# Hybrid layer: ALiBi attention and gated linear recurrence, then gated feed-forward

A Trainium2 kernel in Tile, and a series of changes to it. Each change is traced through the code, then its result is given.

The kernel streams 292 weight pieces of [128, 4, 512], each split into high and low float32r halves, and multiplies them with activations that are split in the same way. Piece n is handled at step `now[0]` == n: its matmuls are issued first, then `run_due()` issues the due tasks sorted by time and queue order, with at most one PE task per step. The pieces are q, k and v (0 to 47), `ga` (48 to 63), `pa` (64 to 79), four bands of `xr`, `yr` and `gl` (80 to 127), `pl` (128 to 143), `wo` (144 to 159), `fg` and `fu` (160 to 247) and `fd` (248 to 291). Tiles in `arena` and `tmp` share one slot per tag, and accumulators occupy three two-bank PSUM slots. The framework adds a wait wherever a read follows a write of the same bytes in code order, so what matters is the step at which each task is issued.

## The inputs

The reference program's inputs, by name, type and shape:

~~~text
x: float32 [1, 256, 2048]
norm1_w: float32 [1, 2048]
w_in: float32 [1, 2048, 14336]
q_norm_w: float32 [1, 128]
k_norm_w: float32 [1, 128]
conv_w: float32 [1, 4, 2048]
conv_b: float32 [1, 2048]
w_rg_a: float32 [1, 16, 128, 128]
b_rg_a: float32 [1, 2048]
w_rg_x: float32 [1, 16, 128, 128]
b_rg_x: float32 [1, 2048]
lru_lambda: float32 [1, 2048]
w_proj_attn: float32 [1, 2048, 2048]
w_proj_lru: float32 [1, 2048, 2048]
w_out: float32 [1, 2048, 2048]
norm2_w: float32 [1, 2048]
w_ffn_gate: float32 [1, 2048, 5632]
w_ffn_up: float32 [1, 2048, 5632]
w_ffn_down: float32 [1, 5632, 2048]
~~~

## The kernel

This version passes the check below.

~~~python
import math
from contextlib import ExitStack
import numpy as np
import concourse.bass as bass
import concourse.tile as tile
from concourse import mybir
from concourse._compat import with_exitstack
F32 = mybir.dt.float32
F32R = mybir.dt.float32r
AF = mybir.ActivationFunctionType
OP = mybir.AluOpType
AX = mybir.AxisListType
P = 128
D = 2048
T = 256
H = 16
HD = 128
DFF = 5632
EPS = 1e-6
CB = 512
KT = 4
NB = D // CB
NF = DFF // CB
SCALE = HD ** -0.5
MASKED = 1e30
V_N1, V_N2, V_CW, V_CB, V_BA, V_BX, V_LAM = 0, 16, 32, 96, 112, 128, 144
V_QN, V_KN = 160, 161
NV = 162
@with_exitstack
def layer(ctx: ExitStack, tc: tile.TileContext, x, xT, vecs, w_in, w_rg_a, w_rg_x,
          w_pa, w_pl, w_out, w_g, w_u, w_d, out):
    nc = tc.nc
    pe, act, dve, pool, sync = nc.tensor, nc.scalar, nc.vector, nc.gpsimd, nc.sync
    const = ctx.enter_context(tc.tile_pool(name="const", bufs=1))
    wp = ctx.enter_context(tc.tile_pool(name="wp", bufs=1))
    arena = ctx.enter_context(tc.tile_pool(name="arena", bufs=1))
    tmp = ctx.enter_context(tc.tile_pool(name="tmp", bufs=1))
    small = ctx.enter_context(tc.tile_pool(name="small", bufs=2))
    dram = ctx.enter_context(tc.tile_pool(name="dram", bufs=1, space=bass.MemoryType.DRAM))
    psum = ctx.enter_context(tc.tile_pool(name="psum", bufs=2, space=bass.MemoryType.PSUM))
    ctx.enter_context(tc.manual_schedule())
    x_rows = x.rearrange("(h p) n -> p h n", p=P)
    xT_rows = xT.rearrange("(k p) t -> p k t", p=P)
    out_rows = out.rearrange("(k p) t -> p k t", p=P)
    pieces = []
    def block_pieces(w, col, nk):
        for k in range(0, nk, KT):
            pieces.append((w, k, col))
    plan = []
    def block(kind, j, w, col, nk):
        plan.append((kind, j, len(pieces), nk // KT))
        block_pieces(w, col, nk)
    for b in range(NB):
        for n, kind in enumerate("qkv"):
            block(kind, b, w_in, n * D + b * CB, D // P)
    for j in range(NB):
        block("ga", j, w_in, 5 * D + j * CB, D // P)
    for j in range(NB):
        block("pa", j, w_pa, j * CB, D // P)
    for b in range(NB):
        block("xr", b, w_in, 3 * D + b * CB, D // P)
        block("yr", b, w_in, 4 * D + b * CB, D // P)
        block("gl", b, w_in, 6 * D + b * CB, D // P)
    for j in range(NB):
        block("pl", j, w_pl, j * CB, D // P)
    for j in range(NB):
        block("wo", j, w_out, j * CB, D // P)
    for j in range(NF):
        block("fg", j, w_g, j * CB, D // P)
        block("fu", j, w_u, j * CB, D // P)
    for j in range(NB):
        block("fd", j, w_d, j * CB, DFF // P)
    raw, parts = {}, {}
    def load(n):
        if n >= len(pieces):
            return
        w, k, c = pieces[n]
        raw[n] = wp.tile([P, KT, CB], F32, name="w_raw", bufs=3)
        src = w[k * P:(k + KT) * P, c:c + CB].rearrange("(k p) n -> p k n", p=P)
        return src if n == 0 else sync.dma_start(raw[n], src)
    def halves_of(r, hi, lo):
        act.activation(hi, r, AF.Copy)
        dve.tensor_tensor(lo, r, hi.bitcast(F32), op=OP.subtract)
    def split(n, step=2):
        if n >= len(pieces):
            return
        parts[n] = []
        for s in range(2):
            r = raw[n][:, 2 * s:2 * s + 2, :]
            hi = wp.tile([P, 2, CB], F32R, name="w_hi", bufs=4)
            lo = wp.tile([P, 2, CB], F32R, name="w_lo", bufs=4)
            parts[n].append((hi, lo))
            if step == 2:
                halves_of(r, hi, lo)
        if step == 2:
            del raw[n]
    first = const.tile([P, 1], F32, name="first")
    dve.memset(first, 1.0)
    act.activation(first, first, AF.Copy, scale=first)
    vec = const.tile([P, NV], F32, name="vec")
    sync.dma_start(vec, vecs)
    def v(base, k=0):
        return vec[:, base + k:base + k + 1]
    def act_block(tag, name):
        return arena.tile([P, 2, KT, T], F32R, name=name, tag=tag)
    hT = [act_block(f"h{c}", "hT") for c in range(NB)]
    xc = [tmp.tile([P, KT, T], F32, name="xc", tag=f"t{c}") for c in range(NB)]
    def load_x(c):
        sync.dma_start(xc[c], xT_rows[:, c * KT:(c + 1) * KT, :])
    def scaled_part(dst, src, base, c, k):
        s = v(base, c * KT + k)
        act.activation(dst[:, 0, k, :], src[:, k, :], AF.Copy, scale=s)
        dve.scalar_tensor_tensor(dst[:, 1, k, :], src[:, k, :], s, dst[:, 0, k, :].bitcast(F32),
                                 op0=OP.mult, op1=OP.subtract)
    def scaled_parts(dst, src, base, c):
        for k in range(KT):
            scaled_part(dst, src, base, c, k)
    src0 = load(0)
    for k in range(KT):
        sync.dma_start(xc[0][:, k], xT_rows[:, k, :])
        sync.dma_start(raw[0][:, k], src0[:, k])
    load_x(1)
    load(1)
    load_x(2)
    load(2)
    load_x(3)
    split(0, 1)
    for k in range(KT):
        scaled_part(hT[0], xc[0], V_N1, 0, k)
        hi, lo = parts[0][k // 2]
        halves_of(raw[0][:, k], hi[:, k % 2], lo[:, k % 2])
    del raw[0]
    ones = const.tile([P, P], F32, name="ones")
    ident = const.tile([P, P], F32, name="ident")
    dist = const.tile([P, 3 * P], F32, name="dist")
    mhalf = const.tile([P, 16], F32, name="mhalf")
    pool.memset(ones, 1.0)
    pool.memset(mhalf, -0.5)
    pool.affine_select(ident, ones, pattern=[[-1, P]], base=0, channel_multiplier=1,
                       compare_op=OP.is_equal, fill=0.0)
    pool.iota(dist[:, :P], pattern=[[-1, P]], base=0, channel_multiplier=1,
              allow_small_or_imprecise_dtypes=True)
    pool.iota(dist[:, P:], pattern=[[-1, 2 * P]], base=P, channel_multiplier=1,
              allow_small_or_imprecise_dtypes=True)
    pool.affine_select(dist[:, :P], dist[:, :P], pattern=[[-1, P]], base=0, channel_multiplier=1,
                       compare_op=OP.is_ge, fill=MASKED)
    pool.affine_select(dist[:, P:], dist[:, P:], pattern=[[-1, 2 * P]], base=P, channel_multiplier=1,
                       compare_op=OP.is_ge, fill=MASKED)
    def rsqrt_mean(name, ss, n, width, where=small):
        r = where.tile([P, width], F32, name=name)
        pool.tensor_scalar(r, ss, 1.0 / n, EPS, op0=OP.mult, op1=OP.add)
        pool.tensor_tensor(r, r, mhalf[:, :width], op=OP.pow)
        return r
    st = {}
    def rows_of(r):
        box = const.tile([P, T], F32, name="rb")
        def on_pe():
            t = aux()
            for h in range(2):
                pe.transpose(t[:, h * P:(h + 1) * P], r[:, h:h + 1].to_broadcast([P, P]), ident)
            later(1, lambda: act.activation(box, t[:, :T], AF.Copy))
        later(1, on_pe, True)
        return box
    def square(c, src, tags, name):
        if c == 0:
            st["sq"] = feat_tile(tags[0], "sq", tags[2])
            act.activation(st["sq"], src, AF.Square)
        else:
            q = feat_tile(tags[1], "sqj", tags[2])
            act.activation(q, src, AF.Square)
            dve.tensor_tensor(st["sq"], st["sq"], q, op=OP.add)
        if c == NB - 1:
            norm(name)
    def norm(name):
        sq = st["sq"]
        dve.tensor_tensor(sq[:, 0:2], sq[:, 0:2], sq[:, 2:4], op=OP.add)
        dve.tensor_tensor(sq[:, 0], sq[:, 0], sq[:, 1], op=OP.add)
        def sums():
            t = aux()
            for h in range(2):
                pe.matmul(t[:, h:h + 1], sq[:, 0, h * P:(h + 1) * P], ones[:, 0:1], start=True, stop=True,
                          skip_group_check=True)
            def after():
                ss = const.tile([P, 2], F32, name="ss" + name)
                act.activation(ss, t[:, 0:2], AF.Copy)
                st["rstd" + name] = rsqrt_mean("rstd" + name, ss, D, 2, const)
                st["rb" + name] = rows_of(st["rstd" + name])
            later(1, after)
        later(1, sums, True)
    cpos = const.tile([P, 16], F32, name="cpos")
    cneg = const.tile([P, 16], F32, name="cneg")
    def softplus_consts():
        lam = vec[:, V_LAM:V_LAM + 16]
        a, e, z, z2, q = (const.tile([P, 16], F32, name=f"sp{i}") for i in range(5))
        dve.tensor_scalar(a, lam, -1.0, None, op0=OP.mult)
        dve.tensor_tensor(e, a, lam, op=OP.max)
        act.activation(e, e, AF.Exp, scale=-1.0)
        dve.tensor_scalar(z, e, 2.0, None, op0=OP.add)
        dve.reciprocal(z, z)
        dve.tensor_tensor(z, z, e, op=OP.mult)
        dve.tensor_tensor(z2, z, z, op=OP.mult)
        dve.tensor_scalar(q, z2, 1.0 / 19, None, op0=OP.mult)
        for n in (17, 15, 13, 11, 9, 7, 5, 3):
            dve.scalar_tensor_tensor(q, q, 1.0 / n, z2, op0=OP.add, op1=OP.mult)
        dve.scalar_tensor_tensor(q, q, 1.0, z, op0=OP.add, op1=OP.mult)
        dve.tensor_scalar(a, a, 0.0, None, op0=OP.max)
        dve.scalar_tensor_tensor(a, q, 2.0, a, op0=OP.mult, op1=OP.add)
        dve.tensor_scalar(cpos, a, 8.0, None, op0=OP.mult)
        dve.tensor_scalar(cneg, a, -8.0, None, op0=OP.mult)
    tasks = []
    now = [0]
    order = [0]
    def later(delay, fn, on_pe=False):
        order[0] += 1
        tasks.append((now[0] + delay, order[0], on_pe, fn))
    def run_due():
        due = sorted(t for t in tasks if t[0] <= now[0] and not t[2])
        for t in due:
            tasks.remove(t)
            t[3]()
        due = sorted(t for t in tasks if t[0] <= now[0] and t[2])
        if due:
            tasks.remove(due[0])
            due[0][3]()
    def aux():
        return psum.tile([P, 2 * CB], F32, name="aux", tag="aux", bufs=1)
    def transposed(src):
        t = aux()
        tv = t.rearrange("p (k h t) -> p k h t", k=KT, h=2)
        for k in range(KT):
            for h in range(2):
                pe.transpose(tv[:, k, h, :], src[:, h, k * P:(k + 1) * P], ident)
        return t
    def parts_of(dst, src):
        act.activation(dst[:, 0], src, AF.Copy)
        later(1, lambda: dve.tensor_tensor(dst[:, 1], src, dst[:, 0].bitcast(F32), op=OP.subtract))
    def gather(acc, dst, then):
        def half(g):
            d = dst[:, 2 * g:2 * g + 2]
            act.activation(d, acc[g][:, :, 1, :], AF.Copy)
            dve.tensor_tensor(d, acc[g][:, :, 0, :], d, op=OP.add)
        later(0, lambda: half(0))
        later(1, lambda: (half(1), then()))
    def half_tile(tag, name, pool_=None, **kw):
        return (pool_ or tmp).tile([P, 2, CB], F32, name=name, tag=tag, **kw)
    def rows(r):
        return r[:, None, :].to_broadcast([P, KT, T])
    def feat(t):
        return t.rearrange("p (k t) -> p k t", k=KT)
    def feat_tile(tag, name, pool_=None):
        return (pool_ or tmp).tile([P, KT, T], F32, name=name, tag=tag)
    attT, lruT, merged, h2T, mid = [], [], [], [], []
    heads = {}
    def qk_done(kind, b, acc):
        def evac():
            s = half_tile("t0" if kind == "q" else "t1", kind + "s")
            for h in range(2):
                act.activation(s[:, h], acc[:, h], AF.Copy, scale=st["rstd1"][:, h:h + 1])
            sq = half_tile("m8", "sq", arena)
            dve.tensor_tensor(sq, s, s, op=OP.mult)
            ss = small.tile([P, 8], F32, name="ss")
            dve.tensor_reduce(ss, sq.rearrange("p h (n d) -> p (h n) d", d=HD), axis=AX.X, op=OP.add)
            r = rsqrt_mean("rq", ss, HD, 8)
            def scale():
                sv = s.rearrange("p h (n d) -> p (h n) d", d=HD)
                dve.tensor_tensor(sv, sv, r[:, :, None].to_broadcast([P, 8, HD]), op=OP.mult)
                def on_pe():
                    t = transposed(s)
                    def after():
                        d = arena.tile([P, KT, T], F32, name=kind + "T", tag="m4" if kind == "q" else "m5")
                        act.activation(d.rearrange("p k t -> p (k t)"), t, AF.Copy,
                                       scale=v(V_QN if kind == "q" else V_KN))
                        heads[kind, b] = d
                        if kind == "k":
                            scores(b)
                    later(1, after)
                later(1, on_pe, True)
            later(1, scale)
        later(3 if kind == "q" and b == 0 else 1, evac)
    def v_done(b, acc):
        def evac():
            s = half_tile(f"m{9 + b % 2}", "vs", arena)
            for h in range(2):
                act.activation(s[:, h], acc[:, h], AF.Copy, scale=st["rstd1"][:, h:h + 1])
            heads["v", b] = s
        later(1, evac)
    def scores(b):
        box = {}
        def on_pe(pair):
            qT, kT = heads["q", b], heads["k", b]
            t = aux().rearrange("p (a n) -> p a n", a=2)
            for a in range(2):
                hd = 2 * pair + a
                pe.matmul(t[:, a, :P], qT[:, hd, :P], kT[:, hd, :P], start=True, stop=True)
                pe.matmul(t[:, a, P:3 * P], qT[:, hd, P:], kT[:, hd, :], start=True, stop=True,
                          skip_group_check=True)
            def after():
                if pair == 0:
                    box["z"] = arena.tile([P, KT, 3 * P], F32, name="z", tag="m6")
                z = box["z"]
                for a in range(2):
                    hd = 2 * pair + a
                    slope = 2.0 ** (-8.0 * (KT * b + hd + 1) / H)
                    dve.scalar_tensor_tensor(z[:, hd], dist, -slope / SCALE, t[:, a, :3 * P],
                                             op0=OP.mult, op1=OP.add)
                if pair == 1:
                    mx = small.tile([P, 2, KT], F32, name="mx")
                    dve.tensor_reduce(mx[:, 0], z[:, :, :P], axis=AX.X, op=OP.max)
                    dve.tensor_reduce(mx[:, 1], z[:, :, P:], axis=AX.X, op=OP.max)
                    dve.tensor_scalar(mx, mx, -SCALE, None, op0=OP.mult)
                    later(1, lambda: exps(z, mx))
            later(1, after)
        def exps(z, mx):
            sums = small.tile([P, 2, KT], F32, name="sums")
            for hd in range(KT):
                for h, sl in ((0, slice(0, P)), (1, slice(P, 3 * P))):
                    act.activation(z[:, hd, sl], z[:, hd, sl], AF.Exp, bias=mx[:, h, hd:hd + 1],
                                   scale=SCALE, accum_out=sums[:, h, hd:hd + 1])
            later(1, lambda: normal(z, sums))
        def normal(z, sums):
            dve.reciprocal(sums, sums)
            for hd in range(KT):
                for h, sl in ((0, slice(0, P)), (1, slice(P, 3 * P))):
                    dve.tensor_scalar(z[:, hd, sl], z[:, hd, sl], sums[:, h, hd:hd + 1], None, op0=OP.mult)
            later(1, lambda: turn(z, 0), True)
            later(1, lambda: turn(z, 1), True)
        def turn(z, pair):
            t = aux().rearrange("p (a n) -> p a n", a=2)
            for a in range(2):
                hd = 2 * pair + a
                pe.transpose(t[:, a, :P], z[:, hd, :P], ident)
                pe.transpose(t[:, a, P:2 * P], z[:, hd, P:2 * P], ident)
                pe.transpose(t[:, a, 2 * P:3 * P], z[:, hd, 2 * P:], ident)
            def after():
                if pair == 0:
                    box["pT"] = arena.tile([P, KT, 3 * P], F32, name="pT", tag="m7")
                act.activation(box["pT"][:, 2 * pair:2 * pair + 2], t[:, :, :3 * P], AF.Copy)
                if pair == 1:
                    later(0, values, True)
            later(1, after)
        def values():
            pT, vs = box["pT"], heads["v", b]
            t = aux()
            tv = t.rearrange("p (k t) -> p k t", k=KT)
            for hd in range(KT):
                c = slice(hd * HD, (hd + 1) * HD)
                pe.matmul(tv[:, hd, :], vs[:, 0, c], pT[:, hd, :T], start=True, stop=False,
                          skip_group_check=True)
                pe.matmul(tv[:, hd, P:], vs[:, 1, c], pT[:, hd, T:], start=False, stop=True,
                          skip_group_check=True)
            def after():
                d = act_block(f"m{b}", "attT")
                parts_of(d, tv)
                attT.append(d)
            later(1, after)
        later(1, lambda: on_pe(0), True)
        later(1, lambda: on_pe(1), True)
    sg = {}
    def gate_of(s, delay=1):
        dve.tensor_tensor(s, s, rows(st["rb1"]), op=OP.mult)
        later(delay, lambda: act.activation(s, s, AF.Sigmoid))
    def ga_done(j, acc):
        if j % 2 == 0:
            sg["pair"] = arena.tile([P, 2, KT, T], F32, name="s", tag=f"m{8 + j // 2}")
        sg[j] = sg["pair"][:, j % 2]
        gather(acc, sg[j], lambda: gate_of(sg[j]))
    def pa_done(j, acc):
        t = feat_tile(f"t{j % 2}", "pa")
        gather(acc, t, lambda: dve.tensor_tensor(sg[j], t, sg[j], op=OP.mult))
    def gl_done(j, acc):
        if j < 2:
            s = (lru["u"], lru["h"])[j][:, 1]
        else:
            s = feat_tile(f"t{2 + j}", "sl")
        sg["l", j] = s
        gather(acc, s, lambda: gate_of(s, 2))
    def pl_done(j, acc):
        t = feat_tile(f"t{j % 2}", "pl")
        def then():
            dve.tensor_tensor(t, t, sg["l", j], op=OP.mult)
            dve.tensor_tensor(t, t, sg[j], op=OP.add)
            merged.append(act_block(f"m{j}", "merged"))
            later(1, lambda: parts_of(merged[j], t))
        gather(acc, t, then)
    lru = {}
    def xr_done(b, acc):
        wg = tmp.tile([P, 2, KT, P], F32, name="wg", tag=f"t{b % 2}")
        for i, w in enumerate((w_rg_a, w_rg_x)):
            sync.dma_start(wg[:, i], w[KT * b:KT * b + KT].rearrange("n c d -> c n d"))
        if b == 0:
            lru["u"] = arena.tile([P, 2, KT, T], F32, name="u", tag="m0")
            lru["h"] = arena.tile([P, 2, KT, T], F32, name="hs", tag="m10")
        u, hs = lru["u"][:, 0], lru["h"][:, 0]
        xp = arena.tile([P, KT, T + 4], F32, name="xp", tag="m3")
        dve.memset(xp[:, :, 0:3], 0.0)
        xv = xp[:, :, 3:T + 3]
        def scaled():
            dve.tensor_tensor(xv, xv, rows(st["rb1"]), op=OP.mult)
            conv(0)
            later(1, lambda: conv(1))
        def conv(g):
            for n in (2 * g, 2 * g + 1):
                f = KT * b + n
                dve.tensor_scalar(u[:, n], xp[:, n, 0:T], v(V_CW, f), v(V_CB, f), op0=OP.mult, op1=OP.add)
                for k in range(1, 4):
                    dve.scalar_tensor_tensor(u[:, n], xp[:, n, k:k + T], v(V_CW + 16 * k, f), u[:, n],
                                             op0=OP.mult, op1=OP.add)
            if g == 1:
                later(1, lambda: gate(0), True)
                later(1, lambda: gate(1), True)
        def gate(i):
            t = aux()
            for n in range(KT):
                pe.matmul(t[:, n * T:(n + 1) * T], wg[:, i, n, :], u[:, n, :], start=True, stop=True,
                          skip_group_check=True)
            def after():
                if i == 0:
                    lru["g"] = arena.tile([P, 2, KT, T], F32, name="ri", tag="m1")
                g = lru["g"]
                for n in range(KT):
                    act.activation(g[:, i, n], t[:, n * T:(n + 1) * T], AF.Sigmoid,
                                   bias=v((V_BA, V_BX)[i], KT * b + n))
                if i == 1:
                    later(1, lambda: decay(g))
            later(1, after)
        def decay(g):
            at = arena.tile([P, 2, KT, T], F32, name="at", tag="m2")
            for n in range(KT):
                f = KT * b + n
                act.activation(at[:, 0, n], g[:, 0, n], AF.Exp, scale=cneg[:, f:f + 1])
                act.activation(at[:, 1, n], g[:, 0, n], AF.Tanh, scale=cpos[:, f:f + 1])
            later(1, lambda: factor(g, at))
        def factor(g, at):
            dve.tensor_tensor(g[:, 0], at[:, 0], at[:, 0], op=OP.mult)
            dve.scalar_tensor_tensor(at[:, 1], g[:, 0], 1.0, at[:, 1], op0=OP.add, op1=OP.mult)
            dve.tensor_tensor(u, u, g[:, 1], op=OP.mult)
            later(1, lambda: act.activation(at[:, 1], at[:, 1], AF.Sqrt))
            later(2, lambda: scan(at))
        def scan(at):
            dve.tensor_tensor(u, u, at[:, 1], op=OP.mult)
            for n in range(KT):
                dve.tensor_tensor_scan(hs[:, n], at[:, 0, n], u[:, n], 0.0, OP.mult, OP.add)
        gather(acc, xv, scaled)
    def yr_done(b, acc):
        s = feat_tile(f"t{2 + b % 2}", "yr")
        def then():
            dve.tensor_tensor(s, s, rows(st["rb1"]), op=OP.mult)
            later(2, lambda: act.activation(s, s, AF.Gelu_apprx_tanh))
            later(5, product)
        def product():
            dve.tensor_tensor(s, s, lru["h"][:, 0], op=OP.mult)
            lruT.append(act_block(f"m{4 + b}", "lruT"))
            later(1, lambda: halves_of(s, lruT[b][:, 0], lruT[b][:, 1]))
        gather(acc, s, then)
    x1d = dram.tile([P, NB, KT, T], F32, name="x1d")
    res = {}
    def residual(j, src):
        res[j] = feat_tile(f"t{j % 2}", "xb")
        sync.dma_start(res[j], src)
    def add(xb, acc, f):
        for s in (1, 0):
            dve.tensor_tensor(xb[:, f], acc[f.start // 2][:, f.start % 2:(f.stop - 1) % 2 + 1, s, :],
                              xb[:, f], op=OP.add)
    def wo_done(j, acc):
        xb = res[j]
        def then():
            add(xb, acc, slice(2, 4))
            pool.dma_start(x1d[:, j], xb)
            h2T.append(act_block(f"h{j}", "h2T"))
            later(1, parts)
        def parts():
            scaled_parts(h2T[j], xb, V_N2, j)
            square(j, xb, ("t2", "t3", tmp), "2")
        later(0, lambda: add(xb, acc, slice(0, 2)))
        later(1, then)
    ff = {}
    def fg_done(j, acc):
        g = feat_tile(f"t{j % 2}", "fg")
        def scaled():
            s = feat_tile("t2", "fs")
            dve.tensor_tensor(g, g, rows(st["rb2"]), op=OP.mult)
            later(1, lambda: act.activation(s, g, AF.Sigmoid))
            later(2, lambda: silu(s))
        def silu(s):
            dve.tensor_tensor(g, g, s, op=OP.mult)
            ff[j] = g
        gather(acc, g, lambda: later(3 if j == 0 else 0, scaled))
    def fu_done(j, acc):
        u = feat_tile("t3", "fu")
        def scaled():
            dve.tensor_tensor(u, u, rows(st["rb2"]), op=OP.mult)
            dve.tensor_tensor(u, u, ff[j], op=OP.mult)
            mid.append(act_block(f"m{j}", "mid"))
            later(1, lambda: parts_of(mid[j], u))
        gather(acc, u, lambda: later(2 if j == 0 else 0, scaled))
    def fd_done(j, acc):
        xb = res[j]
        def then():
            add(xb, acc, slice(2, 4))
            sync.dma_start(out_rows[:, j * KT:(j + 1) * KT], xb)
        later(0, lambda: add(xb, acc, slice(0, 2)))
        later(1, then)
    def last_evac(acc, f):
        xb = res[NB - 1]
        add(xb, acc, slice(f, f + 1))
        (sync, act)[f // 2].dma_start(out_rows[:, (NB - 1) * KT + f], xb[:, f])
    left = {"pa": attT, "pl": lruT, "wo": merged, "fg": h2T, "fu": h2T, "fd": mid}
    done = {"q": lambda b, a: qk_done("q", b, a), "k": lambda b, a: qk_done("k", b, a), "v": v_done,
            "ga": ga_done, "pa": pa_done, "xr": xr_done, "yr": yr_done, "gl": gl_done, "pl": pl_done,
            "wo": wo_done, "fg": fg_done, "fu": fu_done, "fd": fd_done}
    def tokens_first(acc, a, n, first, last):
        for k in range(KT):
            hi, lo = (p[:, k % 2, :] for p in parts[n][k // 2])
            for h in range(2):
                ah, al = (a[:, s, k, h * P:(h + 1) * P] for s in range(2))
                o = acc[:, h, :]
                pe.matmul(o, ah, hi, start=(first and k == 0), stop=False)
                pe.matmul(o, ah, lo, start=False, stop=False)
                pe.matmul(o, al, hi, start=False, stop=(last and k == KT - 1))
    def features_first(acc, a, n, first, last, fs=range(KT)):
        for g in range(2):
            mine = [(k, f) for k in range(KT) for f in fs if f // 2 == g]
            for k, f in mine:
                hi, lo = (p[:, k % 2, f * P:(f + 1) * P] for p in parts[n][k // 2])
                o = acc[g][:, f % 2]
                start, stop = first and k == 0, last and k == KT - 1
                pe.matmul(o, hi, a[:, :, k, :], start=start, stop=False, skip_group_check=True)
                pe.matmul(o[:, 0, :], lo, a[:, 0, k, :], start=False, stop=stop, skip_group_check=True)
    for kind, j, n0, count in plan:
        rows_first = kind in "qkv"
        if rows_first:
            acc = psum.tile([P, 2, CB], F32, name="acc", tag="acc", bufs=3)
        else:
            acc = [psum.tile([P, 2, 2, T], F32, name="acc", tag="acc", bufs=3) for g in range(2)]
        src = left.get(kind, hT)
        for i in range(count):
            n = n0 + i
            if n:
                load(n + 2)
            if 0 < n + 1 < NB:
                scaled_parts(hT[n + 1], xc[n + 1], V_N1, n + 1)
            split(n + 1)
            first, last = i == 0, i == count - 1
            if i == count - 2 and kind == "wo":
                residual(j, xT_rows[:, j * KT:(j + 1) * KT, :])
            if i == count - 2 and kind == "fd":
                residual(j, x1d[:, j])
            if rows_first:
                tokens_first(acc, src[i], n, first, last)
            elif n < len(pieces) - 1:
                features_first(acc, src[i], n, first, last)
            else:
                for f in (0, 2, 1, 3):
                    features_first(acc, src[i], n, first, last, [f])
                    last_evac(acc, f)
                break
            del parts[n]
            if n < NB:
                square(n, xc[n], ("m8", "m9", arena), "1")
            if n == 48:
                softplus_consts()
            if last:
                done[kind](j, acc)
            run_due()
            now[0] += 1
    while tasks:
        run_due()
        now[0] += 1
_INS = ["x", "xT", "vecs", "w_in", "w_rg_a", "w_rg_x", "w_proj_attn", "w_proj_lru", "w_out",
        "w_ffn_gate", "w_ffn_up", "w_ffn_down"]
def kernel(**inputs):
    import concourse.bacc as bacc
    from concourse.bass_utils import run_bass_kernel_spmd
    a = {k: np.asarray(v) for k, v in inputs.items()}
    def cols(v):
        return v.reshape(-1, P).T
    given = {
        "x": a["x"][0],
        "xT": a["x"][0].T,
        "vecs": np.concatenate(
            [cols(a["norm1_w"][0]), cols(a["norm2_w"][0])]
            + [cols(a["conv_w"][0, k]) for k in range(4)]
            + [cols(a[k][0]) for k in ("conv_b", "b_rg_a", "b_rg_x", "lru_lambda", "q_norm_w", "k_norm_w")],
            axis=1),
    }
    for k in _INS[3:]:
        given[k] = a[k][0]
    nc = bacc.Bacc("TRN2", target_bir_lowering=False, num_devices=1)
    arrays, args = {}, []
    for name in _INS:
        arr = np.ascontiguousarray(given[name])
        arrays[f"in_{name}"] = arr
        args.append(nc.dram_tensor(f"in_{name}", arr.shape, mybir.dt.from_np(arr.dtype), kind="ExternalInput").ap())
    args.append(nc.dram_tensor("out_0", (D, T), F32, kind="ExternalOutput").ap())
    with tile.TileContext(nc) as tc:
        layer(tc, *args)
    r = run_bass_kernel_spmd(nc, [arrays], core_ids=[0])
    return np.ascontiguousarray(r.results[0]["out_0"].T).reshape(1, T, D)
~~~

## The check

Each version is built for the chip and then run in the instruction-level simulator with its race detector on. The run must end, and the outputs must be finite and agree with the reference within bounds. A version can fail by a data race (a PSUM bank conflict among them), a semaphore race, a deadlock, NaN or inf, wrong values, a read of memory that it has not written, or a refusal by the build. The simulator fills memory that was never written with NaN and refuses most reads of bytes that still belong to an earlier tile. Tile gives a tile its slot at its first write; tiles of one tag take their slots in the order in which the code first writes them, while other ready work may be reordered; a deadlock over slots is found when the kernel is built.

## Change 1, to the kernel above

~~~diff
--- before.py
+++ after.py
@@ -466,10 +466,9 @@
         def then():
             add(xb, acc, slice(2, 4))
             pool.dma_start(x1d[:, j], xb)
-            h2T.append(act_block(f"h{j}", "h2T"))
-            later(1, parts)
-        def parts():
-            scaled_parts(h2T[j], xb, V_N2, j)
+            d = act_block(f"h{j}", "h2T")
+            scaled_parts(d, xb, V_N2, j)
+            h2T.append(d)
             square(j, xb, ("t2", "t3", tmp), "2")
         later(0, lambda: add(xb, acc, slice(0, 2)))
         later(1, then)
~~~

In `wo_done`, the change moves the `scaled_parts` and `square` calls from a task one step later into `then`, and appends to `h2T` after the split is issued. Two things are to be checked: whether both halves of every `h2T[j]` are written before the `fg` matmuls read them, and whether `sums` has read the `sq` tile of tag `t2` before `fs` takes that slot.

`wo_done(j)` is called at pieces 147, 151, 155 and 159, and its `then` runs one step later, at 148, 152, 156 and 160. There `scaled_parts(d, xb, V_N2, j)` issues, for each of four `k`, the ScalarE copy into `dst[:, 0, k, :]` and the VectorE operation into `dst[:, 1, k, :]`; neither is deferred. The first `fg` block is pieces 160 to 163 and takes `src[i]` at piece 160 + i. `h2T[3]`, written at step 160, is first read at 163, and the other three are written by 156. Both halves precede their matmuls in the code.

`square(j, xb, ("t2", "t3", tmp), "2")` with j = 3 calls `norm` at step 160, and `later(1, sums, True)` is due at 161. The last `gate` task left the PE list at 123, so `sums` reads `sq` at 161. `fg_done(0)` is called at 163, its `scaled` runs at 167, and the Sigmoid that first writes `fs` is issued at 168. By then every access to `sq` lies earlier in the code, so the `t2` slot can pass on.

Verdict: it passes the check.

Result: the version passed the check.

## Change 2, on top of change 1

~~~diff
--- before.py
+++ after.py
@@ -356,9 +356,9 @@
         later(1, lambda: on_pe(0), True)
         later(1, lambda: on_pe(1), True)
     sg = {}
-    def gate_of(s, delay=1):
+    def gate_of(s):
         dve.tensor_tensor(s, s, rows(st["rb1"]), op=OP.mult)
-        later(delay, lambda: act.activation(s, s, AF.Sigmoid))
+        act.activation(s, s, AF.Sigmoid)
     def ga_done(j, acc):
         if j % 2 == 0:
             sg["pair"] = arena.tile([P, 2, KT, T], F32, name="s", tag=f"m{8 + j // 2}")
@@ -373,14 +373,15 @@
         else:
             s = feat_tile(f"t{2 + j}", "sl")
         sg["l", j] = s
-        gather(acc, s, lambda: gate_of(s, 2))
+        gather(acc, s, lambda: gate_of(s))
     def pl_done(j, acc):
         t = feat_tile(f"t{j % 2}", "pl")
         def then():
             dve.tensor_tensor(t, t, sg["l", j], op=OP.mult)
             dve.tensor_tensor(t, t, sg[j], op=OP.add)
-            merged.append(act_block(f"m{j}", "merged"))
-            later(1, lambda: parts_of(merged[j], t))
+            d = act_block(f"m{j}", "merged")
+            parts_of(d, t)
+            merged.append(d)
         gather(acc, t, then)
     lru = {}
     def xr_done(b, acc):
@@ -396,8 +397,8 @@
         xv = xp[:, :, 3:T + 3]
         def scaled():
             dve.tensor_tensor(xv, xv, rows(st["rb1"]), op=OP.mult)
-            conv(0)
-            later(1, lambda: conv(1))
+            later(1, lambda: conv(0))
+            later(2, lambda: conv(1))
         def conv(g):
             for n in (2 * g, 2 * g + 1):
                 f = KT * b + n
@@ -445,12 +446,13 @@
         s = feat_tile(f"t{2 + b % 2}", "yr")
         def then():
             dve.tensor_tensor(s, s, rows(st["rb1"]), op=OP.mult)
-            later(2, lambda: act.activation(s, s, AF.Gelu_apprx_tanh))
-            later(5, product)
+            act.activation(s, s, AF.Gelu_apprx_tanh)
+            later(6, product)
         def product():
             dve.tensor_tensor(s, s, lru["h"][:, 0], op=OP.mult)
-            lruT.append(act_block(f"m{4 + b}", "lruT"))
-            later(1, lambda: halves_of(s, lruT[b][:, 0], lruT[b][:, 1]))
+            d = act_block(f"m{4 + b}", "lruT")
+            parts_of(d, s)
+            lruT.append(d)
         gather(acc, s, then)
     x1d = dram.tile([P, NB, KT, T], F32, name="x1d")
     res = {}
@@ -478,8 +480,8 @@
         def scaled():
             s = feat_tile("t2", "fs")
             dve.tensor_tensor(g, g, rows(st["rb2"]), op=OP.mult)
-            later(1, lambda: act.activation(s, g, AF.Sigmoid))
-            later(2, lambda: silu(s))
+            act.activation(s, g, AF.Sigmoid)
+            later(1, lambda: silu(s))
         def silu(s):
             dve.tensor_tensor(g, g, s, op=OP.mult)
             ff[j] = g
@@ -489,8 +491,9 @@
         def scaled():
             dve.tensor_tensor(u, u, rows(st["rb2"]), op=OP.mult)
             dve.tensor_tensor(u, u, ff[j], op=OP.mult)
-            mid.append(act_block(f"m{j}", "mid"))
-            later(1, lambda: parts_of(mid[j], u))
+            d = act_block(f"m{j}", "mid")
+            parts_of(d, u)
+            mid.append(d)
         gather(acc, u, lambda: later(2 if j == 0 else 0, scaled))
     def fd_done(j, acc):
         xb = res[j]
@@ -502,7 +505,7 @@
     def last_evac(acc, f):
         xb = res[NB - 1]
         add(xb, acc, slice(f, f + 1))
-        (sync, act)[f // 2].dma_start(out_rows[:, (NB - 1) * KT + f], xb[:, f])
+        (sync, act)[f % 2].dma_start(out_rows[:, (NB - 1) * KT + f], xb[:, f])
     left = {"pa": attT, "pl": lruT, "wo": merged, "fg": h2T, "fu": h2T, "fd": mid}
     done = {"q": lambda b, a: qk_done("q", b, a), "k": lambda b, a: qk_done("k", b, a), "v": v_done,
             "ga": ga_done, "pa": pa_done, "xr": xr_done, "yr": yr_done, "gl": gl_done, "pl": pl_done,
@@ -549,7 +552,7 @@
             elif n < len(pieces) - 1:
                 features_first(acc, src[i], n, first, last)
             else:
-                for f in (0, 2, 1, 3):
+                for f in range(KT):
                     features_first(acc, src[i], n, first, last, [f])
                     last_evac(acc, f)
                 break
~~~

The change issues several sigmoid, gelu and split operations earlier, starts `conv` a step later, runs `product` after six steps with `parts_of`, and reorders the final stores. Two things are to be checked: whether `scan` writes `lru["h"][:, 0]` before `product` reads it, and whether both halves of `lruT[3]` are written before the first `pl` block's matmuls read them.

`xr_done(3)` is called at piece 119, and `scaled` runs at 120. The two `conv` calls fall at 121 and 122, the two `gate` tasks at 123 and 124, their sigmoids at 124 and 125, `decay` at 126, `factor` at 127 and `scan` at 129. `yr_done(3)` is called at 123, its `then` runs at 124, and `later(6, product)` is due at 130. The other bands have the same spacing, so `scan` precedes `product` by one step in each.

At step 130 `parts_of(d, s)` issues the ScalarE copy into `dst[:, 0]`, but its subtract into `dst[:, 1]` goes through `later(1, ...)` and is due at 131. The first `pl` block is pieces 128 to 131 and takes `lruT[3]` at 131. Within a step the matmuls are issued before `run_due()`, so `pe.matmul(o, hi, a[:, :, k, :], ...)` reads both halves of `lruT[3]` ahead of the subtract.

`lruT[3]` has tag `m7`, whose earlier tile is `pT`. No write of `[:, 1]` precedes the read, so no wait exists, and the matmuls read bytes that `pT` left.

Verdict: it reads memory that it has not written, or goes out of bounds.

Result: the version read memory that it had not written, or went out of bounds.

~~~text
RuntimeError: Attempt to read data for sbuf tensor lruT_6213 (id: 792) accessed memory that's potentially conflicting with
  - pT_2597 (line 336, id: 378)
~~~

## Change 3, to the kernel above

~~~diff
--- before.py
+++ after.py
@@ -356,9 +356,9 @@
         later(1, lambda: on_pe(0), True)
         later(1, lambda: on_pe(1), True)
     sg = {}
-    def gate_of(s, delay=1):
+    def gate_of(s):
         dve.tensor_tensor(s, s, rows(st["rb1"]), op=OP.mult)
-        later(delay, lambda: act.activation(s, s, AF.Sigmoid))
+        later(1, lambda: act.activation(s, s, AF.Sigmoid))
     def ga_done(j, acc):
         if j % 2 == 0:
             sg["pair"] = arena.tile([P, 2, KT, T], F32, name="s", tag=f"m{8 + j // 2}")
@@ -373,7 +373,7 @@
         else:
             s = feat_tile(f"t{2 + j}", "sl")
         sg["l", j] = s
-        gather(acc, s, lambda: gate_of(s, 2))
+        gather(acc, s, lambda: gate_of(s))
     def pl_done(j, acc):
         t = feat_tile(f"t{j % 2}", "pl")
         def then():
@@ -445,12 +445,13 @@
         s = feat_tile(f"t{2 + b % 2}", "yr")
         def then():
             dve.tensor_tensor(s, s, rows(st["rb1"]), op=OP.mult)
-            later(2, lambda: act.activation(s, s, AF.Gelu_apprx_tanh))
+            later(1, lambda: act.activation(s, s, AF.Gelu_apprx_tanh))
             later(5, product)
         def product():
             dve.tensor_tensor(s, s, lru["h"][:, 0], op=OP.mult)
-            lruT.append(act_block(f"m{4 + b}", "lruT"))
-            later(1, lambda: halves_of(s, lruT[b][:, 0], lruT[b][:, 1]))
+            d = act_block(f"m{4 + b}", "lruT")
+            parts_of(d, s)
+            lruT.append(d)
         gather(acc, s, then)
     x1d = dram.tile([P, NB, KT, T], F32, name="x1d")
     res = {}
~~~

The change gives every `gate_of` sigmoid a one-step delay, issues the gelu one step earlier, and has `product` split its result with `parts_of` at once instead of `halves_of` a step later. Two things are to be checked: whether `lruT[3][:, 1]` is written before the first `pl` block reads it, and whether each gate in `sg["l", j]` is past its sigmoid before `pl_done` multiplies by it.

`yr_done(3)` is called at piece 123. Its `then` runs at 124 and queues the gelu for 125 and `product` for 129. At 129 `parts_of(d, s)` issues the copy into `d[:, 0]` and queues the subtract into `d[:, 1]` for 130. The first `pl` block covers pieces 128 to 131 and takes `src[3]` at 131, where the matmuls come after everything issued at 130. Both halves of `lruT[3]` are thus written one step ahead of their reader. The subtract still needs `s`, in tag `t3`; the next tile there is `sqj`, which `wo_done(1)` first writes after piece 151.

The `gl` blocks end at pieces 91, 103, 115 and 127. For each, `gate_of(s)` runs one step later, at 92, 104, 116 and 128, and queues the sigmoid for 93, 105, 117 and 129. `pl_done(j)` is called at 131 + 4j, and its `then` multiplies `t` by `sg["l", j]` at 132, 136, 140 and 144. Every sigmoid precedes its reader, the closest pair being 129 and 144.

Verdict: it passes the check.

Result: the version passed the check.

## Change 4, to the kernel above

~~~diff
--- before.py
+++ after.py
@@ -356,9 +356,9 @@
         later(1, lambda: on_pe(0), True)
         later(1, lambda: on_pe(1), True)
     sg = {}
-    def gate_of(s, delay=1):
+    def gate_of(s):
         dve.tensor_tensor(s, s, rows(st["rb1"]), op=OP.mult)
-        later(delay, lambda: act.activation(s, s, AF.Sigmoid))
+        act.activation(s, s, AF.Sigmoid)
     def ga_done(j, acc):
         if j % 2 == 0:
             sg["pair"] = arena.tile([P, 2, KT, T], F32, name="s", tag=f"m{8 + j // 2}")
@@ -373,14 +373,15 @@
         else:
             s = feat_tile(f"t{2 + j}", "sl")
         sg["l", j] = s
-        gather(acc, s, lambda: gate_of(s, 2))
+        gather(acc, s, lambda: gate_of(s))
     def pl_done(j, acc):
         t = feat_tile(f"t{j % 2}", "pl")
         def then():
             dve.tensor_tensor(t, t, sg["l", j], op=OP.mult)
             dve.tensor_tensor(t, t, sg[j], op=OP.add)
-            merged.append(act_block(f"m{j}", "merged"))
-            later(1, lambda: parts_of(merged[j], t))
+            d = act_block(f"m{j}", "merged")
+            parts_of(d, t)
+            merged.append(d)
         gather(acc, t, then)
     lru = {}
     def xr_done(b, acc):
@@ -479,8 +480,8 @@
         def scaled():
             s = feat_tile("t2", "fs")
             dve.tensor_tensor(g, g, rows(st["rb2"]), op=OP.mult)
-            later(1, lambda: act.activation(s, g, AF.Sigmoid))
-            later(2, lambda: silu(s))
+            act.activation(s, g, AF.Sigmoid)
+            later(1, lambda: silu(s))
         def silu(s):
             dve.tensor_tensor(g, g, s, op=OP.mult)
             ff[j] = g
@@ -503,7 +504,7 @@
     def last_evac(acc, f):
         xb = res[NB - 1]
         add(xb, acc, slice(f, f + 1))
-        (sync, act)[f // 2].dma_start(out_rows[:, (NB - 1) * KT + f], xb[:, f])
+        (sync, act)[f % 2].dma_start(out_rows[:, (NB - 1) * KT + f], xb[:, f])
     left = {"pa": attT, "pl": lruT, "wo": merged, "fg": h2T, "fu": h2T, "fd": mid}
     done = {"q": lambda b, a: qk_done("q", b, a), "k": lambda b, a: qk_done("k", b, a), "v": v_done,
             "ga": ga_done, "pa": pa_done, "xr": xr_done, "yr": yr_done, "gl": gl_done, "pl": pl_done,
@@ -550,7 +551,7 @@
             elif n < len(pieces) - 1:
                 features_first(acc, src[i], n, first, last)
             else:
-                for f in (0, 2, 1, 3):
+                for f in range(KT):
                     features_first(acc, src[i], n, first, last, [f])
                     last_evac(acc, f)
                 break
~~~

The change issues the sigmoids of `gate_of` and `fg_done` at once, splits `merged` in the same step, and takes the last four output blocks in ascending order on alternating queues. Two things are to be checked: whether `ff[j]` holds the finished product before `fu_done` reads it, and whether each `last_evac` reads a finished sum in `acc` while matmuls for the next `f` run.

`fg_done(0)` is called at piece 163, so `half(1)` runs at 164 and `scaled` at 167, where the product with `rb2` and the Sigmoid into `s` are issued in that order. `silu` follows at 168 and sets `ff[0]`. `fu_done(0)` is called at 167; its `then` at 168 queues `scaled` for 170. For j from 1 on, a non-PE task queued with delay 0 inside `run_due()` runs at the next step: `scaled` at 165 + 8j, `silu` at 166 + 8j and the `fu` use of `ff[j]` at 169 + 8j. The product is complete in the code before each read.

At piece 291, `features_first(acc, src[i], n, first, last, [f])` issues all four `k` for one `f`, ending with `stop`, before `last_evac(acc, f)`. The `add` therefore follows every matmul of that sum and waits for them. `acc[g][:, f % 2]` is 512 fp32 values, one 2 KiB bank, so the next `f` writes another bank. The Trainium skill, "PSUM — Partial Sum Buffer", says that engines on different banks do not collide.

Verdict: it passes the check.

Result: the version passed the check.

## Change 5, on top of change 4

~~~diff
--- before.py
+++ after.py
@@ -446,12 +446,13 @@
         s = feat_tile(f"t{2 + b % 2}", "yr")
         def then():
             dve.tensor_tensor(s, s, rows(st["rb1"]), op=OP.mult)
-            later(2, lambda: act.activation(s, s, AF.Gelu_apprx_tanh))
+            act.activation(s, s, AF.Gelu_apprx_tanh)
             later(5, product)
         def product():
             dve.tensor_tensor(s, s, lru["h"][:, 0], op=OP.mult)
-            lruT.append(act_block(f"m{4 + b}", "lruT"))
-            later(1, lambda: halves_of(s, lruT[b][:, 0], lruT[b][:, 1]))
+            d = act_block(f"m{4 + b}", "lruT")
+            parts_of(d, s)
+            lruT.append(d)
         gather(acc, s, then)
     x1d = dram.tile([P, NB, KT, T], F32, name="x1d")
     res = {}
@@ -467,10 +468,9 @@
         def then():
             add(xb, acc, slice(2, 4))
             pool.dma_start(x1d[:, j], xb)
-            h2T.append(act_block(f"h{j}", "h2T"))
-            later(1, parts)
-        def parts():
-            scaled_parts(h2T[j], xb, V_N2, j)
+            d = act_block(f"h{j}", "h2T")
+            scaled_parts(d, xb, V_N2, j)
+            h2T.append(d)
             square(j, xb, ("t2", "t3", tmp), "2")
         later(0, lambda: add(xb, acc, slice(0, 2)))
         later(1, then)
@@ -491,8 +491,9 @@
         def scaled():
             dve.tensor_tensor(u, u, rows(st["rb2"]), op=OP.mult)
             dve.tensor_tensor(u, u, ff[j], op=OP.mult)
-            mid.append(act_block(f"m{j}", "mid"))
-            later(1, lambda: parts_of(mid[j], u))
+            d = act_block(f"m{j}", "mid")
+            parts_of(d, u)
+            mid.append(d)
         gather(acc, u, lambda: later(2 if j == 0 else 0, scaled))
     def fd_done(j, acc):
         xb = res[j]
@@ -504,7 +505,7 @@
     def last_evac(acc, f):
         xb = res[NB - 1]
         add(xb, acc, slice(f, f + 1))
-        (sync, act)[f % 2].dma_start(out_rows[:, (NB - 1) * KT + f], xb[:, f])
+        (sync, act)[f // 2].dma_start(out_rows[:, (NB - 1) * KT + f], xb[:, f])
     left = {"pa": attT, "pl": lruT, "wo": merged, "fg": h2T, "fu": h2T, "fd": mid}
     done = {"q": lambda b, a: qk_done("q", b, a), "k": lambda b, a: qk_done("k", b, a), "v": v_done,
             "ga": ga_done, "pa": pa_done, "xr": xr_done, "yr": yr_done, "gl": gl_done, "pl": pl_done,
~~~

The change issues the gelu at once, splits `lruT`, `h2T` and `mid` in the step that produces them, and assigns the last stores to queues by `f // 2`. Two things are to be checked: whether the delayed subtract in `parts_of` writes `lruT[3][:, 1]` before the first `pl` block reads it, and whether `st["rb2"]` is written before `fg_done` and `fu_done` read it.

`yr_done(3)` is called at piece 123, and its `then` at 124 issues the gelu and queues `product` for 129. There `parts_of(d, s)` issues the copy into `dst[:, 0]` and queues the subtract into `dst[:, 1]` for 130. The first `pl` block is pieces 128 to 131, and its matmuls on `lruT[3]` are issued at 131. The deferred half is in the code one step before them, so the matmuls have a write to wait for.

`wo_done(3)` is called at piece 159, and its `then` at 160 calls `square`, which reaches `norm("2")`. `sums` is due on the PE at 161, `after` runs at 162 and sets `st["rb2"]`, the transposes of `rows_of` run at 163, and `act.activation(box, t[:, :T], AF.Copy)` fills the tile at 164. The last `gate` task ran at 123, so nothing delays these PE tasks. `fg_done(0)` is called at 163 and its `scaled` runs at 167; the `scaled` of `fu_done(0)` runs at 170. Both read `rb2` after the copy of step 164, and all later blocks come after them.

Verdict: it passes the check.

Result: the version passed the check.

## Change 6, on top of change 1

~~~diff
--- before.py
+++ after.py
@@ -379,8 +379,9 @@
         def then():
             dve.tensor_tensor(t, t, sg["l", j], op=OP.mult)
             dve.tensor_tensor(t, t, sg[j], op=OP.add)
-            merged.append(act_block(f"m{j}", "merged"))
-            later(1, lambda: parts_of(merged[j], t))
+            d = act_block(f"m{j}", "merged")
+            parts_of(d, t)
+            merged.append(d)
         gather(acc, t, then)
     lru = {}
     def xr_done(b, acc):
@@ -445,7 +446,7 @@
         s = feat_tile(f"t{2 + b % 2}", "yr")
         def then():
             dve.tensor_tensor(s, s, rows(st["rb1"]), op=OP.mult)
-            later(2, lambda: act.activation(s, s, AF.Gelu_apprx_tanh))
+            act.activation(s, s, AF.Gelu_apprx_tanh)
             later(5, product)
         def product():
             dve.tensor_tensor(s, s, lru["h"][:, 0], op=OP.mult)
@@ -489,8 +490,9 @@
         def scaled():
             dve.tensor_tensor(u, u, rows(st["rb2"]), op=OP.mult)
             dve.tensor_tensor(u, u, ff[j], op=OP.mult)
-            mid.append(act_block(f"m{j}", "mid"))
-            later(1, lambda: parts_of(mid[j], u))
+            d = act_block(f"m{j}", "mid")
+            parts_of(d, u)
+            mid.append(d)
         gather(acc, u, lambda: later(2 if j == 0 else 0, scaled))
     def fd_done(j, acc):
         xb = res[j]
@@ -502,7 +504,7 @@
     def last_evac(acc, f):
         xb = res[NB - 1]
         add(xb, acc, slice(f, f + 1))
-        (sync, act)[f // 2].dma_start(out_rows[:, (NB - 1) * KT + f], xb[:, f])
+        (sync, act)[f % 2].dma_start(out_rows[:, (NB - 1) * KT + f], xb[:, f])
     left = {"pa": attT, "pl": lruT, "wo": merged, "fg": h2T, "fu": h2T, "fd": mid}
     done = {"q": lambda b, a: qk_done("q", b, a), "k": lambda b, a: qk_done("k", b, a), "v": v_done,
             "ga": ga_done, "pa": pa_done, "xr": xr_done, "yr": yr_done, "gl": gl_done, "pl": pl_done,
@@ -549,7 +551,7 @@
             elif n < len(pieces) - 1:
                 features_first(acc, src[i], n, first, last)
             else:
-                for f in (0, 2, 1, 3):
+                for f in range(KT):
                     features_first(acc, src[i], n, first, last, [f])
                     last_evac(acc, f)
                 break
~~~

The change splits `merged` and `mid` in the step that produces them, issues the gelu at once, and takes the last output blocks in ascending order on alternating queues. Two things are to be checked: whether both halves of `merged[3]` are written before the first `wo` block reads them, and whether each `last_evac` reads a finished sum in `acc` while matmuls for the next `f` run.

`pl_done(3)` is called at piece 143, and `gather` runs `half(1)` and `then` at 144. The multiply and the add on `t` come first; `parts_of(d, t)` then copies into `d[:, 0]`, and the subtract into `d[:, 1]` is due at 145. The first `wo` block is pieces 144 to 147 and takes `src[3]` at 147, two steps after the second half is issued. Tag `m3` held `xp`, whose last reader is `conv(1)` of band 3 at step 121, so the slot is free for that write.

At piece 291 the loop calls `features_first` for one `f`, whose eight matmuls run through `k` = 0 to 3 and close with `stop`, and only then `last_evac`. Its `add` reads `acc[f // 2][:, f % 2]` after those matmuls in the code and waits for them. An accumulator is [128, 2, 2, 256] fp32, 4 KiB per partition, and each `f % 2` half is 2 KiB, exactly one bank. With f ascending, VectorE reads a finished bank while the PE fills a different one, so no partial sum is read and no bank is shared.

Verdict: it passes the check.

Result: the version passed the check.

## Change 7, on top of change 3

~~~diff
--- before.py
+++ after.py
@@ -467,10 +467,9 @@
         def then():
             add(xb, acc, slice(2, 4))
             pool.dma_start(x1d[:, j], xb)
-            h2T.append(act_block(f"h{j}", "h2T"))
-            later(1, parts)
-        def parts():
-            scaled_parts(h2T[j], xb, V_N2, j)
+            d = act_block(f"h{j}", "h2T")
+            scaled_parts(d, xb, V_N2, j)
+            h2T.append(d)
             square(j, xb, ("t2", "t3", tmp), "2")
         later(0, lambda: add(xb, acc, slice(0, 2)))
         later(1, then)
~~~

In `wo_done`, the change issues `scaled_parts` and `square` inside `then` instead of one step later, and appends to `h2T` after `scaled_parts`. Two things are to be checked: whether `xb` holds the complete residual sum before `scaled_parts`, `square` and the `x1d` store read it, and whether both halves of `h2T[3]` are written before the first `fg` block's matmuls read them.

`residual(j, ...)` fills `xb` by DMA at piece 146 + 4j, and `wo_done(j)` is called one piece later. `later(0, lambda: add(xb, acc, slice(0, 2)))` runs at 147 + 4j and `then` at 148 + 4j. `then` begins with `add(xb, acc, slice(2, 4))`; each `add` sums both `s` = 1 and `s` = 0 of its accumulator. The store into `x1d`, `scaled_parts` and `square` are all printed after that call. All four blocks of `xb` are summed before any of the three readers, and the framework makes each reader wait for the VectorE writes.

For j = 3 `then` runs at step 160. `scaled_part` issues the ScalarE copy into `dst[:, 0, k, :]` and the VectorE subtraction into `dst[:, 1, k, :]` for `k` = 0 to 3, all in that step, and `h2T.append(d)` follows. The first `fg` block is pieces 160 to 163 and evaluates `src[3]` at 163. Both halves of `h2T[3]` are therefore issued three steps ahead of the matmuls that read them, and the list has its fourth entry by then.

Verdict: it passes the check.

Result: the version passed the check.

## Change 8, on top of change 5

~~~diff
--- before.py
+++ after.py
@@ -397,8 +397,8 @@
         xv = xp[:, :, 3:T + 3]
         def scaled():
             dve.tensor_tensor(xv, xv, rows(st["rb1"]), op=OP.mult)
-            conv(0)
-            later(1, lambda: conv(1))
+            later(1, lambda: conv(0))
+            later(2, lambda: conv(1))
         def conv(g):
             for n in (2 * g, 2 * g + 1):
                 f = KT * b + n
@@ -505,7 +505,7 @@
     def last_evac(acc, f):
         xb = res[NB - 1]
         add(xb, acc, slice(f, f + 1))
-        (sync, act)[f // 2].dma_start(out_rows[:, (NB - 1) * KT + f], xb[:, f])
+        (sync, act)[f % 2].dma_start(out_rows[:, (NB - 1) * KT + f], xb[:, f])
     left = {"pa": attT, "pl": lruT, "wo": merged, "fg": h2T, "fu": h2T, "fd": mid}
     done = {"q": lambda b, a: qk_done("q", b, a), "k": lambda b, a: qk_done("k", b, a), "v": v_done,
             "ga": ga_done, "pa": pa_done, "xr": xr_done, "yr": yr_done, "gl": gl_done, "pl": pl_done,
~~~

The change delays both `conv` calls of `xr_done` by one step, leaves the delay of `product` at five, and alternates the last output stores between two queues. Two things are to be checked: whether `scan` is issued before the `product` that reads `lru["h"][:, 0]`, and whether `conv` has written all of `u` before the `gate` matmuls read it.

For band 0, `xr_done(0)` is called at piece 83 and `scaled` runs at 84. `conv(0)` and `conv(1)` follow at 85 and 86, the gates at 87 and 88, their sigmoids at 88 and 89, `decay` at 90 and `factor` at 91. `later(2, lambda: scan(at))` is therefore due at 93. `yr_done(0)` is called at 87, and its `then` at 88 queues `product` with delay 5, also due at 93. `run_due()` sorts by time and then by queue order; `product` was queued at step 88 and `scan` at 91, so `product` runs first.

Only `conv(1)` queues the gates, and it does so after its own writes at 86, with `conv(0)` already issued at 85. All four `u[:, n]` precede both gates, so that place holds.

`scan` of band 0 makes the first write of `hs`. When `product` reads `lru["h"][:, 0]`, tag `m10` still holds `vs` of attention band 3, and the read has no earlier write to wait for. It takes the bytes of that older tile.

Verdict: it reads memory that it has not written, or goes out of bounds.

Result: the version read memory that it had not written, or went out of bounds.

~~~text
RuntimeError: Attempt to read data for sbuf tensor hs_3898 (id: 532) accessed memory that's potentially conflicting with
  - vs_2289 (line 245, id: 343)
~~~

## Change 9, on top of change 3

~~~diff
--- before.py
+++ after.py
@@ -379,8 +379,9 @@
         def then():
             dve.tensor_tensor(t, t, sg["l", j], op=OP.mult)
             dve.tensor_tensor(t, t, sg[j], op=OP.add)
-            merged.append(act_block(f"m{j}", "merged"))
-            later(1, lambda: parts_of(merged[j], t))
+            d = act_block(f"m{j}", "merged")
+            parts_of(d, t)
+            merged.append(d)
         gather(acc, t, then)
     lru = {}
     def xr_done(b, acc):
@@ -551,7 +552,7 @@
             elif n < len(pieces) - 1:
                 features_first(acc, src[i], n, first, last)
             else:
-                for f in (0, 2, 1, 3):
+                for f in range(KT):
                     features_first(acc, src[i], n, first, last, [f])
                     last_evac(acc, f)
                 break
~~~

The change splits `merged` in the step that computes it, and takes the last four output blocks in ascending order of `f`. Two things are to be checked: whether `last_evac` can read one half of `acc[g]` while matmuls write the other half without a bank conflict, and whether both halves of `merged[3]` are written before the first `wo` block's matmuls read them.

An accumulator is `[P, 2, 2, T]` in fp32, 2 × 2 × 256 × 4 = 4096 bytes per partition. `acc[g][:, f % 2]` is 2048 bytes, and PSUM tiles are padded to whole banks, so the two halves of one `acc[g]` are two separate banks. At piece 291 `last_evac(acc, 0)` reads the first bank of `acc[0]` while the matmuls of f = 1 write the second, and f = 2 and 3 do the same in `acc[1]`. The Trainium skill, "PSUM — Partial Sum Buffer", puts a collision at one bank and quadrant used by two engines at once; here the banks differ. Each `add` also follows, in the code, all matmuls of its own `f`.

`pl_done(3)` is called at piece 143, and its `then` runs at 144. After the multiply and the add on `t`, `parts_of(d, t)` copies into `d[:, 0]` and queues the subtract into `d[:, 1]` for 145. The first `wo` block is pieces 144 to 147 and takes `merged[3]` at 147, after both writes have been issued.

Verdict: it passes the check.

Result: the version passed the check.

## Change 10, on top of change 5

~~~diff
--- before.py
+++ after.py
@@ -236,9 +236,7 @@
         later(1, lambda: dve.tensor_tensor(dst[:, 1], src, dst[:, 0].bitcast(F32), op=OP.subtract))
     def gather(acc, dst, then):
         def half(g):
-            d = dst[:, 2 * g:2 * g + 2]
-            act.activation(d, acc[g][:, :, 1, :], AF.Copy)
-            dve.tensor_tensor(d, acc[g][:, :, 0, :], d, op=OP.add)
+            dve.tensor_tensor(dst[:, 2 * g:2 * g + 2], acc[g][:, :, 0, :], acc[g][:, :, 1, :], op=OP.add)
         later(0, lambda: half(0))
         later(1, lambda: (half(1), then()))
     def half_tile(tag, name, pool_=None, **kw):
@@ -505,7 +503,7 @@
     def last_evac(acc, f):
         xb = res[NB - 1]
         add(xb, acc, slice(f, f + 1))
-        (sync, act)[f // 2].dma_start(out_rows[:, (NB - 1) * KT + f], xb[:, f])
+        (sync, act)[f % 2].dma_start(out_rows[:, (NB - 1) * KT + f], xb[:, f])
     left = {"pa": attT, "pl": lruT, "wo": merged, "fg": h2T, "fu": h2T, "fd": mid}
     done = {"q": lambda b, a: qk_done("q", b, a), "k": lambda b, a: qk_done("k", b, a), "v": v_done,
             "ga": ga_done, "pa": pa_done, "xr": xr_done, "yr": yr_done, "gl": gl_done, "pl": pl_done,
~~~

The change replaces the copy and add in `gather` by one `tensor_tensor` on the two halves of `acc[g]`, and alternates the last stores between two queues. Two things are to be checked: whether one DVE instruction may take both of its tensor inputs from PSUM, and whether each final store waits until `add` has written its `xb[:, f]`.

In `gather`, `acc` is a list of two tiles from the `psum` pool, and `dst` lies in SBUF. The new line passes `acc[g][:, :, 0, :]` as the first input of `dve.tensor_tensor` and `acc[g][:, :, 1, :]` as the second. Both are full [128, 2, 256] tensors in PSUM; neither is a per-partition scalar. The version it starts from copied one of them to SBUF with ScalarE first. The Trainium skill, "PSUM — Partial Sum Buffer", states that a VectorE instruction may take at most one tensor input from PSUM, and that a second is read as zeros. The line is not a legal instruction, and on the chip it would drop the product with the low activation half.

Each final store is printed after `add` on the same `xb[:, f]`, so it waits for VectorE, and `add` itself pairs one PSUM input with one in SBUF. That place holds.

The first `gather` comes from `ga_done(0)` at piece 51, whose `half(0)` is issued in the same step. The build stops at that `tensor_tensor`.

Verdict: the build refuses it.

Result: the version was refused by the build.

~~~text
AssertionError: tensor_tensor: in0 and in1 cannot both be in PSUM; an instruction reads at most one non-scalar input from PSUM (copy one to SBUF first)
  line 564, in layer: run_due()
  line 220, in run_due: t[3]()
  line 240, in <lambda>: later(0, lambda: half(0))
  line 239, in half: dve.tensor_tensor(dst[:, 2 * g:2 * g + 2], acc[g][:, :, 0, :], acc[g][:, :, 1, :], op=OP.add)
~~~
